# A change to a kernel

A Trainium2 kernel in Tile for eight cores. Each change is traced through the code before it is run; then its result is given, and at the end why.

## The inputs

From the reference program:

~~~python
D_MODEL = 1024
BATCH = 1
SEQ = 256
DEPTH = 2
HEAD_DIM = 64
SWA_Q_HEADS = 8
SWA_KV_HEADS = 2
SWA_WINDOW = 128
SWA_BLOCK = 128
MOBA_HEADS = 8
MOBA_BLOCK = 256
MOBA_TOPK = 3
MOBA_Q_CHUNK = 128
GLA_HEADS = 4
GLA_DK = 64
GLA_DV = 128
GLA_GATE_RANK = 16
GLA_GATE_TEMP = 16.0
GLA_CHUNK = 64
N_BRANCH = 3
SWA_OUT_W = SWA_Q_HEADS * HEAD_DIM
MOBA_OUT_W = MOBA_HEADS * HEAD_DIM
GLA_OUT_W = GLA_HEADS * GLA_DV
D_FF = 2816
N_EXPERTS = 8
TOP_K = 2
D_FF_EXPERT = 1408
RMS_EPS = 1e-6
N_DENSE = (DEPTH + 1) // 2
N_MOE = DEPTH // 2
IN_WIDTHS = (SWA_Q_HEADS * HEAD_DIM, SWA_KV_HEADS * HEAD_DIM, SWA_KV_HEADS * HEAD_DIM,
             MOBA_HEADS * HEAD_DIM, MOBA_HEADS * HEAD_DIM, MOBA_HEADS * HEAD_DIM,
             GLA_HEADS * GLA_DK, GLA_HEADS * GLA_DK, GLA_HEADS * GLA_DV, GLA_HEADS * GLA_DV,
             GLA_GATE_RANK, N_BRANCH * D_MODEL)
IN_TOTAL = sum(IN_WIDTHS)
kernel_name = 'hybrid_swa_moba_gla_moe_block'
_drawn_inputs = setup_float32
def setup_float32(seed: int = 0) -> dict:
    key = jax.random.key(0)
    ks = jax.random.split(key, 20)
    f32 = jnp.float32
    def nrm(k, shape, scale):
        return jax.random.normal(k, shape, f32) * scale
    def gain(k, shape):
        return 1.0 + 0.02 * jax.random.normal(k, shape, f32)
    return {
        'x': nrm(ks[0], (BATCH, SEQ, D_MODEL), 1.0),
        'norm1_g': gain(ks[1], (DEPTH, D_MODEL)),
        'w_in': nrm(ks[2], (DEPTH, D_MODEL, IN_TOTAL), D_MODEL ** -0.5),
        'swa_sinks': nrm(ks[3], (DEPTH, SWA_Q_HEADS), 0.5),
        'gla_w_gate': nrm(ks[4], (DEPTH, GLA_GATE_RANK, GLA_HEADS * GLA_DK), GLA_GATE_RANK ** -0.5),
        'gla_b_gate': nrm(ks[5], (DEPTH, GLA_HEADS * GLA_DK), 0.1),
        'gla_norm_g': gain(ks[6], (DEPTH, GLA_OUT_W)),
        'w_branch_a': nrm(ks[7], (DEPTH, SWA_OUT_W, D_MODEL), SWA_OUT_W ** -0.5),
        'w_branch_b': nrm(ks[8], (DEPTH, MOBA_OUT_W, D_MODEL), MOBA_OUT_W ** -0.5),
        'w_branch_c': nrm(ks[9], (DEPTH, GLA_OUT_W, D_MODEL), GLA_OUT_W ** -0.5),
        'w_o': nrm(ks[10], (DEPTH, D_MODEL, D_MODEL), D_MODEL ** -0.5),
        'norm2_g': gain(ks[11], (DEPTH, D_MODEL)),
        'ffn_w_gate': nrm(ks[12], (N_DENSE, D_MODEL, D_FF), D_MODEL ** -0.5),
        'ffn_w_up': nrm(ks[13], (N_DENSE, D_MODEL, D_FF), D_MODEL ** -0.5),
        'ffn_w_down': nrm(ks[14], (N_DENSE, D_FF, D_MODEL), D_FF ** -0.5),
        'moe_router': nrm(ks[15], (N_MOE, D_MODEL, N_EXPERTS), D_MODEL ** -0.5),
        'moe_w_gate': nrm(ks[16], (N_MOE, N_EXPERTS, D_MODEL, D_FF_EXPERT), D_MODEL ** -0.5),
        'moe_w_up': nrm(ks[17], (N_MOE, N_EXPERTS, D_MODEL, D_FF_EXPERT), D_MODEL ** -0.5),
        'moe_w_down': nrm(ks[18], (N_MOE, N_EXPERTS, D_FF_EXPERT, D_MODEL), D_FF_EXPERT ** -0.5),
        'final_norm_g': gain(ks[19], (D_MODEL,)),
    }
def setup_float32(seed=0):
    import zlib
    import numpy as np
    out = dict(_drawn_inputs(seed))
    spreads = {}
    factors = {}
    for name, (base, spread) in spreads.items():
        noise = np.random.default_rng([zlib.crc32(name.encode()), seed]).standard_normal(out[name].shape)
        drawn = base * np.exp(spread * noise) if base else spread * noise
        out[name] = jnp.asarray(drawn.astype(out[name].dtype))
    for name, factor in factors.items():
        out[name] = (out[name] * factor).astype(out[name].dtype)
    return out
def setup_inputs():
    return {k: jnp.asarray(v).astype(jnp.bfloat16) for k, v in setup_float32(0).items()}
~~~

## The kernel

This version passes the check below. Parts that the changes do not touch are left out, as marked.

~~~python
from concourse import mybir
import concourse.bass as bass
BF = mybir.dt.bfloat16
HF = mybir.dt.float16
F32 = mybir.dt.float32
U32 = mybir.dt.uint32
AF = mybir.ActivationFunctionType
ALU = mybir.AluOpType
AX = mybir.AxisListType
GROUPS = [list(range(8))]
CORES = ("core_a", "core_b", "hbm")
NEG = -1.0e30
EPS = 1e-6
# ... lines 14 to 26 left out
def kernel(tc, ins, outs):
# ... lines 28 to 30 left out
    with contextlib.ExitStack() as es:
        cp = es.enter_context(tc.sbuf_pool(name="consts", bufs=1))
# ... lines 33 to 35 left out
        wps = es.enter_context(tc.psum_pool(name="warm", bufs=1)).tile([128, 512], F32, name="wps")
        K(tc, nc, ins, out, cp, wp, ap, pp, wps).run()
class Acts:
# ... lines 39 to 42 left out
    def st(self, b, k):
        return self.flat[:, k, b * 128:(b + 1) * 128]
class K:
    def __init__(self, tc, nc, ins, out, cp, wp, ap, pp, wps):
        self.wps = wps
        self.tc, self.nc, self.ins, self.out = tc, nc, ins, out
        self.cp, self.wp, self.ap, self.pp = cp, wp, ap, pp
    def ps(self, name, dt=F32):
        n = 512 if dt == F32 else 1024
        return self.pp.tile([128, n], dt, name=name, tag="ps")
    def at(self, shape, dt, name, bufs=1):
        return self.ap.tile(shape, dt, name=name, tag=name, bufs=bufs)
    def after(self, dma, inst):
        if inst is None:
            return dma
        self.tc.add_manual_dep(
            dma.ins, inst.ins.name,
            mybir.DependencyInfo(mybir.DependencyClass.Sync, mybir.DependencyReason.DATA),
            reason="pace weight loads",
        )
        return dma
    def warm(self, n, after):
# ... lines 65 to 86 stand in the diff
        g.memset(self.tri[:], 1.0)
        g.affine_select(out=self.tri[:], in_=self.tri[:], compare_op=ALU.is_ge, fill=0.0,
                        base=0, pattern=[[1, 128]], channel_multiplier=-1)
        g.memset(self.tri[0:64, 64:128], 0.0)
        self.su = cp.tile([128, 128], BF, name="su")
        g.memset(self.su[:], 1.0)
        g.affine_select(out=self.su[:], in_=self.su[:], compare_op=ALU.is_gt, fill=0.0,
                        base=0, pattern=[[-1, 128]], channel_multiplier=1)
        g.memset(self.su[64:128, 0:64], 0.0)
        self.ones = cp.tile([128, 128], BF, name="ones")
# ... lines 97 to 107 stand in the diff
                        base=0, pattern=[[1, 128]], channel_multiplier=-1)
        self.mask = cp.tile([128, 384], BF, name="mask")
        g.memset(self.mask[:], 0.0)
# ... lines 111 to 113 left out
        pv = nc.vector.partition_id()
        nc.vector.tensor_copy(out=self.mask[:, 128:256], in_=bank[:, bass.ds(pv // 4, 1), :])
        self.iota8 = cp.tile([128, 8], F32, name="iota8")
        for e in range(8):
# ... lines 118 to 125 stand in the diff
        self.nsink = cp.tile([128, 2, 2], F32, name="nsink")
# ... lines 127 to 157 stand in the diff
        s = pid // 4
        r2 = pid // 2
        kb0 = 512 + r2 * 64 + s * 256 + s * pid * 128 - s * r2 * 64
        ko1 = kb0 + s * 64
        vo0 = kb0 + 128 + s * 384
        vo1 = ko1 + 128 + s * 384
        odd = pid % 2
        wi = ins["w_in"]
        def ld(c, n, off):
            self.after(nc.sync.dma_start(
                out=w[:, :, c:c + n], in_=wi[l, :, off].rearrange("(k p) f -> p k f", p=128)), after)
# ... lines 169 to 177 stand in the diff
        ld(576, 64, bass.ds(vo1, 64))
        ld(640, 64, bass.ds(3328 + pid * 64, 64))
        return w
    def load_gates(self, l, after=None):
        nc, pid = self.nc, self.pid
        w = self.wp.tile([128, 8, 384], BF, name=f"wgt{l}", tag="wgt")
        for b in range(3):
            self.after(nc.sync.dma_start(
                out=w[:, :, b * 128:(b + 1) * 128],
                in_=self.ins["w_in"][l, :, bass.ds(3856 + b * 1024 + pid * 128, 128)].rearrange("(k p) f -> p k f", p=128)), after)
        return w
    def load_branch(self, l, after=None):
        nc, ins = self.nc, self.ins
        wab = self.wp.tile([128, 8, 128], BF, name=f"wab{l}", tag="wab")
        wc = self.wp.tile([64, 8, 128], BF, name=f"wc{l}", tag="wc")
        wo = self.wp.tile([128, 1024], BF, name=f"wo{l}", tag="wo")
        self.after(nc.sync.dma_start(out=wab[:, 0:4, :], in_=ins["w_branch_a"][l].rearrange("(k p) f -> p k f", p=128)), after)
        self.after(nc.sync.dma_start(out=wab[:, 4:8, :], in_=ins["w_branch_b"][l].rearrange("(k p) f -> p k f", p=128)), after)
        self.after(nc.sync.dma_start(out=wc[:], in_=ins["w_branch_c"][l].rearrange("(k p) f -> p k f", p=64)), after)
        self.after(nc.sync.dma_start(out=wo[:], in_=ins["w_o"][l]), after)
        return wab, wc, wo
    def load_ffn_gu(self, after=None):
        nc, ins = self.nc, self.ins
# ... lines 201 to 208 left out
    def load_ffn_d(self, after=None):
        nc, ins = self.nc, self.ins
        d = self.wp.tile([128, 3, 1024], BF, name="ffd")
        self.after(nc.sync.dma_start(out=d[:, 0:2, :], in_=ins["ffn_w_down"][0, 0:256].rearrange("(k p) f -> p k f", p=128)), after)
        self.after(nc.sync.dma_start(out=d[0:96, 2, :], in_=ins["ffn_w_down"][0, 256:352]), after)
        return d
    def load_moe_rows(self, t, w, ks, after=None):
        for k in ks:
            self.after(self.nc.sync.dma_start(
                out=t[:, k:k + 1, :], in_=self.ins[w][0, 0, k * 128:(k + 1) * 128].rearrange("(k p) f -> p k f", p=128)), after)
    def load_x(self):
        nc = self.nc
        xt = self.at([128, 2, 1024], BF, "xt")
        nc.sync.dma_start(out=xt[:, 0, :], in_=self.ins["x"][0, 0:128, :])
        nc.scalar.dma_start(out=xt[:, 1, :], in_=self.ins["x"][0, 128:256, :])
        self.xt = xt
    def first_norm(self):
        nc = self.nc
# ... lines 227 to 232 stand in the diff
        rstd = self.at([128, 2], F32, "rstd0")
        nc.scalar.activation(out=rstd[:], in_=ss[:], func=AF.Sqrt, scale=1.0 / 1024, bias=self.eps[:])
        nc.vector.reciprocal(out=rstd[:], in_=rstd[:])
        xn = self.ap.tile([128, 2, 1024], HF, name="xn", tag="parts", bufs=2)
        for b in range(2):
            nc.vector.tensor_scalar(out=xn[:, b, :], in0=xt[:, b, :], scalar1=rstd[:, b:b + 1], scalar2=None, op0=ALU.mult)
        hT = self.at([128, 8, 256], HF, "hflat", bufs=2)
        for q in range(4):
            pt = self.ps(f"xT{q}", HF)
            pv = pt[:, 0:512].rearrange("p (k t) -> p k t", k=2)
            for j in range(2):
                for b in range(2):
                    k = 2 * q + j
                    nc.tensor.transpose(pv[:, j, b * 128:(b + 1) * 128], xn[:, b, k * 128:(k + 1) * 128], self.idh[:])
            for j in range(2):
                k = 2 * q + j
                if q % 2 == 0:
                    nc.scalar.activation(out=hT[:, k, :], in_=pv[:, j, :], func=AF.Copy, scale=self.gains[:, k:k + 1])
# ... lines 251 to 260 stand in the diff
        xs = self.at([128, 8, 32], F32, "xs", bufs=2)
        nc.vector.tensor_copy(out=xs[:].rearrange("p k t -> p (k t)"), in_=pt[:, 0:256])
        return xs
    def featmm(self, out, w, c0, n, hT):
        last = None
        for k in range(8):
            last = self.nc.tensor.matmul(out, lhsT=w[:, k, c0:c0 + n], rhs=hT.mv(k), start=k == 0, stop=k == 7)
# ... lines 268 to 301 stand in the diff
        for b in range(2):
            T.matmul(pb[:, 256 + b * 64:320 + b * 64], lhsT=self.su[:], rhs=gl[:, b, 0:64], start=True, stop=True)
# ... lines 304 to 313 stand in the diff
            pss.append(s)
            hs = slice(64 * h, 64 * h + 64)
# ... lines 316 to 383 stand in the diff
            vs = slice(128 + 64 * h, 192 + 64 * h)
# ... lines 385 to 412 stand in the diff
        csrc = self.at([64, 256], HF, "csrc")
# ... lines 414 to 431 stand in the diff
            p = self.ps(f"pbr{b}")
            if b < 2:
                for k in range(4):
                    i = T.matmul(p[:, 0:256], lhsT=wab[:, 4 * b + k, :], rhs=oall[:, 4 * b + k, :], start=k == 0, stop=k == 3)
                    first = first or i
            else:
                for k in range(8):
                    T.matmul(p[:, 0:256], lhsT=wc[:, k, :], rhs=call[:, k, :], start=k == 0, stop=k == 7)
            zt = self.at([128, 256], F32, f"z{b}")
            V.scalar_tensor_tensor(out=zt[:], in0=tg[b][:], scalar=1.0, in1=p[:, 0:256], op0=ALU.add, op1=ALU.mult)
            z.append(zt)
            if b == 1:
                V.tensor_tensor(out=z[0][:], in0=z[0][:], in1=z[1][:], op=ALU.add)
        y = self.at([128, 256], HF, "y")
        V.tensor_tensor(out=y[:], in0=z[0][:], in1=z[2][:], op=ALU.add)
        parts = self.at([128, 8, 8, 32], HF, "parts", bufs=2)
        self.partials(parts, [(wo[:].unsqueeze(1), 0, 128, y[:])])
        return parts, first
    def partials(self, parts, terms, scale=0.5):
        nc = self.nc
        for j in range(4):
            p = self.ps(f"pp{j}")
            for h in range(2):
                kb = 2 * j + h
                for i, (w, f, n, a) in enumerate(terms):
                    last = nc.tensor.matmul(p[:, h * 256:(h + 1) * 256], lhsT=w[0:n, f, kb * 128:(kb + 1) * 128], rhs=a,
                                     start=i == 0, stop=i == len(terms) - 1)
# ... lines 459 to 470 stand in the diff
        self.exchange(recv[:], parts[:].rearrange("p s k t -> p s (k t)"), rearrange="R p S f -> S p R f")
        pr = self.ps("pr")
        for r in range(8):
            T.matmul(pr[:, 0:256], lhsT=self.idh[:], rhs=recv[:, r, :], start=r == 0, stop=r == 7)
        xn = self.at([128, 8, 32], F32, "xs", bufs=2)
        V.tensor_tensor(out=xn[:].rearrange("p k t -> p (k t)"), in0=xs[:].rearrange("p k t -> p (k t)"), in1=pr[:, 0:256], op=ALU.add)
        sq = self.at([128, 8, 32], BF, "sq")
        S.activation(out=sq[:], in_=xn[:], func=AF.Square)
        pq = self.ps("pq")
# ... lines 480 to 490 stand in the diff
        if last:
            return h
        hT = self.at([128, 8, 8, 32], HF, "hT", bufs=2)
        self.exchange(hT[:].rearrange("p r k t -> p r (k t)"), h[:].rearrange("p k t -> p (k t)"), repeat="R p f -> S p R f")
        flat = None
        if relayout:
# ... lines 497 to 503 stand in the diff
        acts = []
        first = None
        nt = len(widths)
        act = self.at([128, nt, 256], HF, f"act{nt}")
        for i, n in enumerate(widths):
            p = self.ps("pgu")
            f, _ = self.featmm(p[0:n, 0:256], g, i * 128, n, hT)
# ... lines 511 to 518 stand in the diff
            acts.append((i, n, act[0:n, i, :]))
        return acts, first
    def route(self, hT, wr):
        nc = self.nc
        V, S, T = nc.vector, nc.scalar, nc.tensor
        pl = self.ps("plog")
        for b in range(2):
            for k in range(8):
                T.matmul(pl[:, b * 8:b * 8 + 8], lhsT=hT.st(b, k), rhs=wr[:, k, :], start=k == 0, stop=k == 7)
        lg = self.at([128, 2, 8], F32, "lg")
        V.tensor_copy(out=lg[:].rearrange("p b e -> p (b e)"), in_=pl[:, 0:16])
# ... lines 530 to 535 left out
        V.tensor_copy(out=idf[:], in_=i8[:, :, 0:2])
        pr = self.at([128, 2, 2], F32, "prr")
        V.tensor_tensor(out=pr[:, :, 1], in0=m8[:, :, 1], in1=m8[:, :, 0], op=ALU.subtract)
        S.activation(out=pr[:, :, 1], in_=pr[:, :, 1], func=AF.Exp)
        V.tensor_scalar(out=pr[:, :, 0], in0=pr[:, :, 1], scalar1=1.0, scalar2=None, op0=ALU.add)
        V.reciprocal(out=pr[:, :, 0], in_=pr[:, :, 0])
        V.tensor_tensor(out=pr[:, :, 1], in0=pr[:, :, 1], in1=pr[:, :, 0], op=ALU.mult)
        V.scalar_tensor_tensor(out=pr[:], in0=idf[:], scalar=self.pidf[:], in1=pr[:], op0=ALU.is_equal, op1=ALU.mult)
        c = self.at([128, 2], F32, "comb")
        V.tensor_tensor(out=c[:], in0=pr[:, :, 0], in1=pr[:, :, 1], op=ALU.add)
        return c
    def run(self):
# ... lines 548 to 586 stand in the diff
        for b in range(2):
            nc.vector.tensor_scalar(out=dg[:, b, :], in0=self.ident[:], scalar1=c[:, b:b + 1], scalar2=None, op0=ALU.mult)
            nc.tensor.matmul(pc[:, b * 128:(b + 1) * 128], lhsT=self.ones[:], rhs=dg[:, b, :], start=True, stop=True)
        cb = self.at([128, 256], F32, "cb")
        nc.vector.tensor_copy(out=cb[:], in_=pc[:, 0:256])
        p0 = self.ps("pdummy")
        f1 = nc.tensor.matmul(p0[:, 0:8], lhsT=hT.st(0, 0), rhs=wr[:, 0, :], start=True, stop=True)
        self.load_moe_rows(mu, "moe_w_up", range(4, 8), f1)
# ... lines 595 to 601 stand in the diff
            nc.tensor.transpose(pf[0:32, k * 128:(k + 1) * 128], h[:, k, :], self.idh[:])
        fs = self.at([32, 1024], BF, "fs")
        nc.scalar.activation(out=fs[:, 0:512], in_=pf[0:32, 0:512], func=AF.Copy)
        nc.vector.tensor_copy(out=fs[:, 512:1024], in_=pf[0:32, 512:1024])
        fa = self.wp.tile([32, 8, 1024], BF, name="fa", tag="win")
        self.exchange(fa[:], fs[:], repeat="R p f -> S p R f")
        nc.sync.dma_start(out=self.out[0].rearrange("(r t) d -> t r d", t=32), in_=fa[:])
~~~

## The check

Each version is built for the chip and then run in the instruction-level simulator with its race detector on. The run must end, and the outputs must be finite and agree with the reference within bounds. A version can fail by a data race, a semaphore race, a deadlock, NaN or inf, wrong values, a read of memory that it has not written, or a refusal by the build. The simulator fills memory that was never written with NaN and refuses most reads of bytes that still belong to an earlier tile. Tile gives a tile its slot at its first write; tiles of one tag take their slots in the order in which the code first writes them, while other ready work may be reordered; a deadlock over slots is found when the kernel is built. The race detector takes semaphore waits and drains, with what follows from them, as order. Queue order serves between TensorE's matmuls and transposes, except in the row-tile case below; on another engine it does not order a compute instruction's write after an earlier compute instruction's read, whatever the distance. It also counts as data races, when nothing orders them, two engines on one PSUM bank and 32-partition quadrant, reads included; two matmuls from different row tiles of one tiling mode into one bank and quadrant; and two Pool instructions in which different Q7 cores both read or both write the same 16 partitions, the cores being counted from each operand's start partition. A wait on an engine's compute instruction covers its earlier compute instructions. Most reads of SBUF or PSUM bytes last written under another tensor's name are refused, padding included.

## Change 1, to the kernel above

~~~diff
--- before.py
+++ after.py
@@ -65,22 +65,28 @@
         with self.tc.issue_after(after.ins):
             for _ in range(n):
                 self.nc.tensor.matmul(self.wps[:], lhsT=self.wide[:, 0:128], rhs=self.wide[:], start=True, stop=True)
-    def preload_sqrt(self):
-        j = self.at([128, 1], F32, "sqj", bufs=2)
-        self.nc.scalar.activation(out=j[:], in_=self.eps[:], func=AF.Sqrt)
+    def preload(self, func, after):
+        with self.tc.issue_after(after.ins):
+            j = self.at([128, 1], F32, "sqj", bufs=2)
+            self.nc.scalar.activation(out=j[:], in_=self.eps[:], func=func)
     def exchange(self, dst, src, **kw):
         with self.tc.collective(replica_groups=GROUPS, shared_outs=[dst], sems=1) as cc:
             inc = cc.remote_dma_broadcast_einops(dst, src, remote_sem=cc.sems[0], **kw)
             cc.wait_inc(cc.sems[0], inc, acquire=[dst])
-    def consts(self):
+    def consts0(self):
         nc, cp = self.nc, self.cp
         g = nc.gpsimd
+        self.eps = cp.tile([128, 1], F32, name="eps")
+        nc.vector.memset(self.eps[:], EPS)
         self.ident = cp.tile([128, 128], BF, name="ident")
         g.memset(self.ident[:], 0.0)
         g.affine_select(out=self.ident[:], in_=self.ident[:], compare_op=ALU.not_equal, fill=1.0,
                         base=0, pattern=[[-1, 128]], channel_multiplier=1)
         self.idh = cp.tile([128, 128], HF, name="idh")
         g.tensor_copy(out=self.idh[:], in_=self.ident[:])
+    def consts(self):
+        nc, cp = self.nc, self.cp
+        g = nc.gpsimd
         self.wide = cp.tile([128, 512], BF, name="wide")
         g.memset(self.wide[:], 0.0)
         self.tri = cp.tile([128, 128], BF, name="tri")
@@ -97,11 +103,9 @@
         g.memset(self.ones[:], 1.0)
         self.mhalf = cp.tile([128, 2], F32, name="mhalf")
         g.memset(self.mhalf[:], -0.5)
-        self.eps = cp.tile([128, 1], F32, name="eps")
-        g.memset(self.eps[:], EPS)
         self.sgn = cp.tile([128, 1], F32, name="sgn")
-        g.memset(self.sgn[0:64, :], 1.0 / 16)
-        g.memset(self.sgn[64:128, :], -1.0 / 16)
+        g.memset(self.sgn[0:64, :], -1.0 / 16)
+        g.memset(self.sgn[64:128, :], 1.0 / 16)
         bank = cp.tile([128, 2, 128], BF, name="bank")
         g.memset(bank[:], 0.0)
         g.affine_select(out=bank[:, 0, :], in_=bank[:, 0, :], compare_op=ALU.is_gt, fill=NEG,
@@ -118,8 +122,7 @@
             g.memset(self.iota8[:, e:e + 1], float(e))
         self.pidf = cp.tile([128, 1], F32, name="pidf")
         nc.vector.tensor_copy(out=self.pidf[:], in_=self.iota8[:, bass.ds(pv, 1)])
-        sraw = cp.tile([128, 2, 8], BF, name="sraw")
-        nc.scalar.dma_start(out=sraw[:], in_=self.ins["swa_sinks"][:, :].partition_broadcast(128))
+        sraw = self.sraw
         sb = cp.tile([128, 2, 16], F32, name="sb")
         g.memset(sb[:], -NEG)
         nc.vector.tensor_scalar(out=sb[:, :, 0:8], in0=sraw[:], scalar1=-1.0, scalar2=None, op0=ALU.mult)
@@ -127,31 +130,42 @@
         nc.vector.tensor_copy(out=self.nsink[:], in_=sb[:, :, bass.ds(pv * 2, 2)])
     def small_loads(self):
         nc, cp, ins = self.nc, self.cp, self.ins
-        graw = cp.tile([40, 128], BF, name="graw")
-        nc.scalar.dma_start(out=graw[0:16, :], in_=ins["norm1_g"].rearrange("l (k p) -> (l k) p", p=128))
-        nc.scalar.dma_start(out=graw[16:32, :], in_=ins["norm2_g"].rearrange("l (k p) -> (l k) p", p=128))
-        nc.scalar.dma_start(out=graw[32:40, :], in_=ins["final_norm_g"].rearrange("(k p) -> k p", p=128))
-        self.graw = graw
+        self.g1 = cp.tile([16, 128], BF, name="g1")
+        nc.scalar.dma_start(out=self.g1[:], in_=ins["norm1_g"].rearrange("l (k p) -> (l k) p", p=128))
+        self.g2 = cp.tile([24, 128], BF, name="g2")
+        self.sraw = cp.tile([128, 2, 8], BF, name="sraw")
+    def small_loads2(self):
+        nc, ins = self.nc, self.ins
+        nc.sync.dma_start(out=self.sraw[:], in_=ins["swa_sinks"][:, :].partition_broadcast(128))
+        nc.sync.dma_start(out=self.g2[0:16, :], in_=ins["norm2_g"].rearrange("l (k p) -> (l k) p", p=128))
+        nc.sync.dma_start(out=self.g2[16:24, :], in_=ins["final_norm_g"].rearrange("(k p) -> k p", p=128))
     def gains_t(self):
         nc = self.nc
+        self.gains = self.cp.tile([128, 40], F32, name="gains")
         pg = self.ps("pgains", BF)
-        nc.tensor.transpose(pg[:, 0:40], self.graw[:], self.ident[0:40, 0:40])
-        self.gains = self.cp.tile([128, 40], F32, name="gains")
-        nc.vector.tensor_copy(out=self.gains[:], in_=pg[:, 0:40])
+        nc.tensor.transpose(pg[:, 0:16], self.g1[:], self.ident[0:16, 0:16])
+        nc.vector.tensor_copy(out=self.gains[:, 0:16], in_=pg[:, 0:16])
+    def gains_t2(self):
+        nc = self.nc
+        pg = self.ps("pgains2", BF)
+        nc.tensor.transpose(pg[:, 0:24], self.g2[:], self.ident[0:24, 0:24])
+        nc.vector.tensor_copy(out=self.gains[:, 16:40], in_=pg[:, 0:24])
+    def gla_loads(self):
+        nc, cp, ins, pid = self.nc, self.cp, self.ins, self.pid
+        head = pid // 2
+        self.wraw = cp.tile([17, 2, 64], BF, name="wraw")
+        nc.sync.dma_start(out=self.wraw[0:16, :, :], in_=ins["gla_w_gate"][:, :, bass.ds(head * 64, 64)].rearrange("l r d -> r l d"))
+        nc.sync.dma_start(out=self.wraw[16:17, :, :], in_=ins["gla_b_gate"][:, bass.ds(head * 64, 64)].unsqueeze(0))
+    def gla_loads2(self):
+        nc, cp, ins, pid = self.nc, self.cp, self.ins, self.pid
+        self.gnr = cp.tile([128, 2, 64], BF, name="gnr")
+        nc.sync.dma_start(out=self.gnr[:], in_=ins["gla_norm_g"][:, bass.ds(pid * 64, 64)].partition_broadcast(128))
     def gla_small(self):
-        nc, cp, ins = self.nc, self.cp, self.ins
-        pid = self.pid_act
-        head = pid // 2
-        wraw = cp.tile([17, 2, 64], BF, name="wraw")
-        nc.scalar.dma_start(out=wraw[0:16, :, :], in_=ins["gla_w_gate"][:, :, bass.ds(head * 64, 64)].rearrange("l r d -> r l d"))
-        nc.scalar.dma_start(out=wraw[16:17, :, :], in_=ins["gla_b_gate"][:, bass.ds(head * 64, 64)].unsqueeze(0))
+        nc, cp = self.nc, self.cp
         self.wgate = cp.tile([17, 2, 2, 64], BF, name="wgate")
-        nc.gpsimd.tensor_copy(out=self.wgate[:], in_=wraw[:].unsqueeze(2).to_broadcast([17, 2, 2, 64]))
-        gnr = cp.tile([128, 2, 64], BF, name="gnr")
-        src = ins["gla_norm_g"][:, bass.ds(pid * 64, 64)]
-        nc.scalar.dma_start(out=gnr[:], in_=src.partition_broadcast(128))
+        nc.gpsimd.tensor_copy(out=self.wgate[:], in_=self.wraw[:].unsqueeze(2).to_broadcast([17, 2, 2, 64]))
         self.gnh = cp.tile([128, 2, 64], F32, name="gnh")
-        nc.vector.tensor_scalar(out=self.gnh[:], in0=gnr[:], scalar1=0.5, scalar2=None, op0=ALU.mult)
+        nc.gpsimd.tensor_scalar(out=self.gnh[:], in0=self.gnr[:], scalar1=0.5, scalar2=None, op0=ALU.mult)
     def load_win(self, l, after=None):
         nc, ins, pid = self.nc, self.ins, self.pid
         w = self.wp.tile([128, 8, 720], BF, name=f"win{l}", tag="win")
@@ -169,9 +183,13 @@
         ld(704, 16, slice(3840, 3856))
         ld(256, 64, bass.ds(2304 + r2 * 64, 64))
         ld(320, 64, bass.ds(2560 + r2 * 64, 64))
+        if l == 0:
+            self.gla_loads()
         ld(0, 128, bass.ds(pid * 128 + s * 256, 128))
         ld(128, 64, bass.ds(kb0, 64))
         ld(192, 64, bass.ds(ko1, 64))
+        if l == 0:
+            self.gla_loads2()
         ld(384, 64, bass.ds(2816 + pid * 64, 64))
         ld(448, 64, bass.ds(2816 + pid * 64 + 64 - odd * 128, 64))
         ld(512, 64, bass.ds(vo0, 64))
@@ -227,6 +245,8 @@
         xt = self.xt
         junk = self.ap.tile([128, 2, 1024], BF, name="junk", tag="recv", bufs=2)
         ss = self.at([128, 2], F32, "ss0")
+        j = self.at([128, 1], F32, "sqj", bufs=2)
+        nc.scalar.activation(out=j[:], in_=self.eps[:], func=AF.Sqrt)
         nc.scalar.activation(out=junk[:, 0, :], in_=xt[:, 0, :], func=AF.Square, accum_out=ss[:, 0:1])
         nc.vector.scalar_tensor_tensor(out=junk[:, 1, :], in0=xt[:, 1, :], scalar=1.0, in1=xt[:, 1, :],
                                        op0=ALU.mult, op1=ALU.mult, accum_out=ss[:, 1:2])
@@ -251,10 +271,12 @@
                 else:
                     nc.vector.tensor_scalar(out=hT[:, k, :], in0=pv[:, j, :], scalar1=self.gains[:, k:k + 1], scalar2=None, op0=ALU.mult)
         return Acts(flat=hT)
-    def own_residual(self):
-        nc = self.nc
+    def load_own(self):
         xr = self.at([32, 1024], BF, "xr")
-        nc.sync.dma_start(out=xr[:], in_=self.ins["x"][0, bass.ds(self.pid * 32, 32), :])
+        self.nc.sync.dma_start(out=xr[:], in_=self.ins["x"][0, bass.ds(self.pid * 32, 32), :])
+        return xr
+    def own_residual(self, xr):
+        nc = self.nc
         pt = self.ps("xrT", BF)
         for k in range(8):
             nc.tensor.transpose(pt[:, k * 32:(k + 1) * 32], xr[:, k * 128:(k + 1) * 128], self.ident[0:32, 0:32])
@@ -268,34 +290,32 @@
             if k == 0:
                 first = last
         return first, last
-    def attention(self, l, hT, w):
+    def attention(self, l, hT, w, wgt):
+        with self.tc.manual_schedule(engines={mybir.EngineType.PE, mybir.EngineType.Activation, mybir.EngineType.DVE}):
+            return self.attention_body(l, hT, w, wgt)
+    def attention_body(self, l, hT, w, wgt):
         nc = self.nc
         V, S, T = nc.vector, nc.scalar, nc.tensor
-        pcg = self.ps("pcg")
+        pcg = self.ps("pcgz")
         first, _ = self.featmm(pcg[0:16, 0:256], w, 704, 16, hT)
         cgT = self.at([32, 256], HF, "cgT")
         nc.gpsimd.memset(cgT[:], 1.0)
         V.tensor_copy(out=cgT[0:16, :], in_=pcg[0:16, 0:256])
         pcqk = self.ps("pcqk")
         self.featmm(pcqk[:, 0:256], w, 256, 128, hT)
-        pz = self.ps("pz")
-        for b in range(2):
-            T.matmul(pz[:, b * 128:(b + 1) * 128], lhsT=cgT[0:17, b * 128:(b + 1) * 128],
+        for b in range(2):
+            T.matmul(pcg[:, 256 + b * 128:384 + b * 128], lhsT=cgT[0:17, b * 128:(b + 1) * 128],
                      rhs=self.wgate[:, l, :, :], start=True, stop=True)
-        az = self.at([128, 256], F32, "az")
-        S.activation(out=az[:], in_=pz[:, 0:256], func=AF.Abs)
-        S.activation(out=az[:], in_=az[:], func=AF.Exp, scale=-1.0)
-        S.activation(out=az[:], in_=az[:], func=AF.Ln, bias=1.0)
         gl = self.at([128, 2, 128], HF, "gl")
-        V.scalar_tensor_tensor(out=gl[:].rearrange("p b d -> p (b d)"), in0=pz[:, 0:256], scalar=0.0, in1=az[:],
-                               op0=ALU.min, op1=ALU.subtract)
-        pqk = self.ps("pqk")
+        S.activation(out=gl[:].rearrange("p b d -> p (b d)"), in_=pcg[:, 256:512], func=AF.Softplus, scale=-1.0)
+        pq = self.ps("pq_")
+        pk = self.ps("pk_")
         qT = self.at([128, 256], HF, "qT")
         kT = self.at([128, 256], HF, "kT")
-        self.featmm(pqk[:, 0:256], w, 0, 128, hT)
-        self.featmm(pqk[:, 256:512], w, 128, 128, hT)
-        S.activation(out=qT[:], in_=pqk[:, 0:256], func=AF.Copy, scale=0.125)
-        V.tensor_copy(out=kT[:], in_=pqk[:, 256:512])
+        self.featmm(pq[:, 0:256], w, 0, 128, hT)
+        S.activation(out=qT[:], in_=pq[:, 0:256], func=AF.Copy, scale=0.125)
+        self.featmm(pk[:, 0:256], w, 128, 128, hT)
+        V.tensor_copy(out=kT[:], in_=pk[:, 0:256])
         pb = self.ps("pb")
         for b in range(2):
             T.matmul(pb[:, b * 128:(b + 1) * 128], lhsT=gl[:, b, :], rhs=self.tri[:], start=True, stop=True)
@@ -304,10 +324,25 @@
         eb = self.at([128, 256], F32, "eb")
         S.activation(out=eb[:], in_=pb[:, 0:256], func=AF.Exp, scale=self.sgn[:])
         e3 = self.at([128, 2, 64], F32, "e3")
-        S.activation(out=e3[:].rearrange("p b d -> p (b d)"), in_=pb[:, 256:384], func=AF.Exp, scale=1.0 / 16)
+        S.activation(out=e3[:].rearrange("p b d -> p (b d)"), in_=pb[:, 256:384], func=AF.Exp, scale=-1.0 / 16)
+        ptm = []
+        def tokmm(b):
+            p = self.ps(f"ptm{b}")
+            ptm.append(p)
+            for k in range(8):
+                T.matmul(p[:, 0:384], lhsT=hT.st(b, k), rhs=w[:, k, 320:704], start=k == 0, stop=k == 7)
+        kdec = self.at([128, 2, 64], HF, "kdec")
+        vv = self.at([128, 2, 256], HF, "vv")
         P = self.at([128, 2, 384], HF, "P")
         nmax = self.at([128, 2, 2], F32, "nmax")
         den = self.at([128, 2, 2], F32, "den")
+        esk = self.at([128, 2, 2], F32, "esk")
+        qin = self.at([64, 256], F32, "qin")
+        kin = self.at([64, 256], F32, "kin")
+        tokmm(0)
+        V.scalar_tensor_tensor(out=qin[:], in0=pcqk[0:64, 0:256], scalar=0.125, in1=eb[0:64, :], op0=ALU.mult, op1=ALU.mult)
+        V.tensor_tensor(out=kin[:], in0=pcqk[64:128, 0:256], in1=eb[64:128, :], op=ALU.mult)
+        S.activation(out=vv[:, 0, :], in_=ptm[0][:, 64:320], func=AF.Copy)
         pss = []
         for h in range(2):
             s = self.ps(f"score{h}")
@@ -316,68 +351,66 @@
             T.matmul(s[:, 0:384], lhsT=self.ident[:], rhs=self.mask[:], start=True, stop=False, skip_group_check=True)
             T.matmul(s[:, 0:128], lhsT=qT[hs, 0:128], rhs=kT[hs, 0:128], start=False, stop=False, skip_group_check=True)
             T.matmul(s[:, 128:384], lhsT=qT[hs, 128:256], rhs=kT[hs, :], start=False, stop=True, skip_group_check=True)
-            V.tensor_reduce(out=nmax[:, h, 0:1], in_=s[:, 0:128], axis=AX.X, op=ALU.max, negate=True)
-            V.tensor_reduce(out=nmax[:, h, 1:2], in_=s[:, 128:384], axis=AX.X, op=ALU.max, negate=True)
-        ptm = []
-        for b in range(2):
-            p = self.ps(f"ptm{b}")
-            ptm.append(p)
-            for k in range(8):
-                T.matmul(p[:, 0:384], lhsT=hT.st(b, k), rhs=w[:, k, 320:704], start=k == 0, stop=k == 7)
-        nsk = self.nsink[:, l, :].unsqueeze(2).to_broadcast([128, 2, 2])
-        V.tensor_tensor(out=nmax[:], in0=nmax[:], in1=nsk, op=ALU.min)
-        esk = self.at([128, 2, 2], F32, "esk")
-        V.tensor_tensor(out=esk[:], in0=nmax[:], in1=nsk, op=ALU.subtract)
+        tokmm(1)
+        pa = self.ps("pa")
+        for b in range(2):
+            T.matmul(pa[:, b * 128:(b + 1) * 128], lhsT=kin[:, b * 128:(b + 1) * 128], rhs=qin[:, b * 128:(b + 1) * 128],
+                     start=True, stop=True)
         for h in range(2):
+            nsk = self.nsink[:, l, h:h + 1].to_broadcast([128, 2])
+            V.tensor_reduce(out=nmax[:, h, 0:1], in_=pss[h][:, 0:128], axis=AX.X, op=ALU.max, negate=True)
+            V.tensor_reduce(out=nmax[:, h, 1:2], in_=pss[h][:, 128:384], axis=AX.X, op=ALU.max, negate=True)
+            V.tensor_tensor(out=nmax[:, h, :], in0=nmax[:, h, :], in1=nsk, op=ALU.min)
+            V.tensor_tensor(out=esk[:, h, :], in0=nmax[:, h, :], in1=nsk, op=ALU.subtract)
             S.activation(out=P[:, h, 0:128], in_=pss[h][:, 0:128], func=AF.Exp, bias=nmax[:, h, 0:1], accum_out=den[:, h, 0:1])
             S.activation(out=P[:, h, 128:384], in_=pss[h][:, 128:384], func=AF.Exp, bias=nmax[:, h, 1:2], accum_out=den[:, h, 1:2])
-        S.activation(out=esk[:], in_=esk[:], func=AF.Exp)
-        V.tensor_tensor(out=den[:], in0=den[:], in1=esk[:], op=ALU.add)
-        V.reciprocal(out=den[:], in_=den[:])
-        for h in range(2):
-            V.tensor_scalar(out=P[:, h, 0:128], in0=P[:, h, 0:128], scalar1=den[:, h, 0:1], scalar2=None, op0=ALU.mult)
-            V.tensor_scalar(out=P[:, h, 128:384], in0=P[:, h, 128:384], scalar1=den[:, h, 1:2], scalar2=None, op0=ALU.mult)
-        qin = self.at([64, 256], F32, "qin")
-        kin = self.at([64, 256], F32, "kin")
-        V.scalar_tensor_tensor(out=qin[:], in0=pcqk[0:64, 0:256], scalar=0.125, in1=eb[0:64, :], op0=ALU.mult, op1=ALU.mult)
-        V.tensor_tensor(out=kin[:], in0=pcqk[64:128, 0:256], in1=eb[64:128, :], op=ALU.mult)
-        kdec = self.at([128, 2, 64], HF, "kdec")
-        vv = self.at([128, 2, 256], HF, "vv")
-        for b in range(2):
-            V.tensor_tensor(out=kdec[:, b, :], in0=ptm[b][:, 0:64], in1=e3[:, b, :], op=ALU.mult)
-            S.activation(out=vv[:, b, :], in_=ptm[b][:, 64:320], func=AF.Copy)
-        pa = self.ps("pa")
-        for b in range(2):
-            T.matmul(pa[:, b * 128:(b + 1) * 128], lhsT=kin[:, b * 128:(b + 1) * 128], rhs=qin[:, b * 128:(b + 1) * 128],
-                     start=True, stop=True)
+            S.activation(out=esk[:, h, :], in_=esk[:, h, :], func=AF.Exp)
+            if h == 0:
+                V.tensor_tensor(out=kdec[:, 0, :], in0=ptm[0][:, 0:64], in1=e3[:, 0, :], op=ALU.mult)
+        S.activation(out=vv[:, 1, :], in_=ptm[1][:, 64:320], func=AF.Copy)
+        V.tensor_tensor(out=kdec[:, 1, :], in0=ptm[1][:, 0:64], in1=e3[:, 1, :], op=ALU.mult)
         am = self.at([128, 2, 128], HF, "am")
         V.tensor_tensor(out=am[:], in0=pa[:, 0:256].rearrange("p (b t) -> p b t", b=2),
                         in1=self.tri[:].unsqueeze(1).to_broadcast([128, 2, 128]), op=ALU.mult)
-        pus = [self.ps("pu"), self.ps("pu1")]
-        pu = [pus[0][0:64, 0:128], pus[1][0:64, 0:128], pus[0][0:64, 128:256]]
+        pu = [pa[0:64, 256:384], pb[0:64, 384:512], pa[0:64, 384:512]]
         for n in range(3):
             rs_ = slice((n % 2) * 64, (n % 2) * 64 + 64)
             T.matmul(pu[n], lhsT=kdec[rs_, n // 2, :], rhs=vv[rs_, n // 2, 0:128], start=True, stop=True)
         st = self.at([64, 3, 128], F32, "st")
         S.activation(out=st[:, 0, :], in_=pu[0], func=AF.Copy)
-        for n in (1, 2):
-            V.scalar_tensor_tensor(out=st[:, n, :], in0=st[:, n - 1, :], scalar=eb[0:64, 64 * n + 63:64 * n + 64],
-                                   in1=pu[n], op0=ALU.mult, op1=ALU.add)
-        th = self.at([128, 2, 64], F32, "th")
-        rs = self.at([128, 2, 64], F32, "rs")
-        for b in range(2):
-            S.activation(out=th[:, b, :], in_=ptm[b][:, 320:384], func=AF.Tanh, scale=0.5)
-            V.scalar_tensor_tensor(out=rs[:, b, :], in0=th[:, b, :], scalar=1.0, in1=ptm[b][:, 320:384], op0=ALU.add, op1=ALU.mult)
-        nc.gpsimd.tensor_tensor(out=rs[:], in0=rs[:], in1=self.gnh[:, l, :].unsqueeze(1).to_broadcast([128, 2, 64]), op=ALU.mult)
+        po = self.ps("po")
         pT = self.ps("pT", HF)
+        PT = self.at([128, 2, 3, 128], HF, "PT")
+        PTf = PT[:].rearrange("p h j q -> p (h j q)")
         for h in range(2):
+            V.tensor_tensor(out=den[:, h, :], in0=den[:, h, :], in1=esk[:, h, :], op=ALU.add)
+            V.reciprocal(out=den[:, h, :], in_=den[:, h, :])
+            V.tensor_scalar(out=P[:, h, 0:128], in0=P[:, h, 0:128], scalar1=den[:, h, 0:1], scalar2=None, op0=ALU.mult)
+            V.tensor_scalar(out=P[:, h, 128:384], in0=P[:, h, 128:384], scalar1=den[:, h, 1:2], scalar2=None, op0=ALU.mult)
             for j in range(3):
                 c = (h * 3 + j) * 128
                 T.transpose(pT[:, c:c + 128], P[:, h, j * 128:(j + 1) * 128], self.idh[:])
-        PT = self.at([128, 2, 3, 128], HF, "PT")
-        PTf = PT[:].rearrange("p h j q -> p (h j q)")
-        V.tensor_copy(out=PTf[:, 0:384], in_=pT[:, 0:384])
-        S.activation(out=PTf[:, 384:768], in_=pT[:, 384:768], func=AF.Copy)
+            if h == 0:
+                for n in (1, 2):
+                    V.scalar_tensor_tensor(out=st[:, n, :], in0=st[:, n - 1, :], scalar=eb[0:64, 64 * n + 63:64 * n + 64],
+                                           in1=pu[n], op0=ALU.mult, op1=ALU.add)
+        for b in range(2):
+            T.matmul(po[:, b * 128:(b + 1) * 128], lhsT=am[:, b, :], rhs=vv[:, b, 0:128], start=True, stop=False, skip_group_check=True)
+            for n in (2 * b, 2 * b + 1):
+                if n:
+                    r0 = (n % 2) * 64
+                    T.matmul(po[r0:r0 + 64, b * 128:(b + 1) * 128], lhsT=qin[:, 64 * n:64 * n + 64], rhs=st[:, n - 1, :],
+                             start=False, stop=True, skip_group_check=True)
+        S.activation(out=PTf[:, 0:384], in_=pT[:, 0:384], func=AF.Copy)
+        V.tensor_copy(out=PTf[:, 384:768], in_=pT[:, 384:768])
+        th = self.at([128, 2, 64], F32, "th")
+        rs = self.at([128, 2, 64], F32, "rs")
+        gs = self.at([128, 2], F32, "gs")
+        gj = self.at([128, 2, 128], BF, "gj")
+        for b in range(2):
+            S.activation(out=gj[:, b, :], in_=po[:, b * 128:(b + 1) * 128], func=AF.Square, accum_out=gs[:, b:b + 1])
+        for b in range(2):
+            S.activation(out=th[:, b, :], in_=ptm[b][:, 320:384], func=AF.Tanh, scale=0.5)
         pab = self.ps("pab")
         for h in range(2):
             o = pab[64 * h:64 * h + 64, :]
@@ -385,28 +418,21 @@
             T.matmul(o[:, 0:128], lhsT=vv[:, 0, vs], rhs=PT[:, h, 0, :], start=True, stop=True, skip_group_check=True)
             T.matmul(o[:, 128:256], lhsT=vv[:, 0, vs], rhs=PT[:, h, 1, :], start=True, stop=False, skip_group_check=True)
             T.matmul(o[:, 128:256], lhsT=vv[:, 1, vs], rhs=PT[:, h, 2, :], start=False, stop=True, skip_group_check=True)
+        V.tensor_scalar(out=gs[:], in0=gs[:], scalar1=1.0 / 128, scalar2=EPS, op0=ALU.mult, op1=ALU.add)
+        nc.gpsimd.tensor_tensor(out=gs[:], in0=gs[:], in1=self.mhalf[:], op=ALU.pow)
         osrc = self.at([128, 256], HF, "osrc")
         V.tensor_copy(out=osrc[:], in_=pab[:, 0:256])
         oall = self.at([128, 8, 256], HF, "oall")
         self.exchange(oall[:], osrc[:], repeat="R p f -> S p R f")
-        po = self.ps("po")
-        for b in range(2):
-            T.matmul(po[:, b * 128:(b + 1) * 128], lhsT=am[:, b, :], rhs=vv[:, b, 0:128], start=True, stop=False, skip_group_check=True)
-            for n in (2 * b, 2 * b + 1):
-                if n:
-                    r0 = (n % 2) * 64
-                    T.matmul(po[r0:r0 + 64, b * 128:(b + 1) * 128], lhsT=qin[:, 64 * n:64 * n + 64], rhs=st[:, n - 1, :],
-                             start=False, stop=True, skip_group_check=True)
-        gs = self.at([128, 2], F32, "gs")
-        gj = self.at([128, 2, 128], BF, "gj")
-        for b in range(2):
-            S.activation(out=gj[:, b, :], in_=po[:, b * 128:(b + 1) * 128], func=AF.Square, accum_out=gs[:, b:b + 1])
-        V.tensor_scalar(out=gs[:], in0=gs[:], scalar1=1.0 / 128, scalar2=EPS, op0=ALU.mult, op1=ALU.add)
-        nc.gpsimd.tensor_tensor(out=gs[:], in0=gs[:], in1=self.mhalf[:], op=ALU.pow)
+        for b in range(2):
+            V.scalar_tensor_tensor(out=rs[:, b, :], in0=th[:, b, :], scalar=1.0, in1=ptm[b][:, 320:384], op0=ALU.add, op1=ALU.mult)
+            V.tensor_tensor(out=rs[:, b, :], in0=rs[:, b, :], in1=self.gnh[:, l, :], op=ALU.mult)
         oc = self.at([128, 2, 64], HF, "oc")
         for b in range(2):
             V.scalar_tensor_tensor(out=oc[:, b, :], in0=po[:, b * 128:b * 128 + 64], scalar=gs[:, b:b + 1], in1=rs[:, b, :],
                                    op0=ALU.mult, op1=ALU.mult)
+        pg = [self.ps("pg0")]
+        self.featmm(pg[0][:, 0:256], wgt, 0, 128, hT)
         pcT = self.ps("pcT", HF)
         for b in range(2):
             T.transpose(pcT[0:64, b * 128:(b + 1) * 128], oc[:, b, :], self.idh[:])
@@ -414,18 +440,19 @@
         S.activation(out=csrc[:], in_=pcT[0:64, 0:256], func=AF.Copy)
         call = self.at([64, 8, 256], HF, "call")
         self.exchange(call[:], csrc[:], repeat="R p f -> S p R f")
-        return oall, call, first
-    def mix(self, l, hT, wgt, wbr, oall, call):
+        tg = []
+        for b in range(3):
+            if b:
+                pg.append(self.ps(f"pg{b}"))
+                self.featmm(pg[b][:, 0:256], wgt, b * 128, 128, hT)
+            t = self.at([128, 256], F32, f"tg{b}")
+            S.activation(out=t[:], in_=pg[b][:, 0:256], func=AF.Tanh, scale=0.5)
+            tg.append(t)
+        return oall, call, tg, first
+    def mix(self, l, tg, wbr, oall, call):
         nc = self.nc
         V, S, T = nc.vector, nc.scalar, nc.tensor
         wab, wc, wo = wbr
-        tg = []
-        for b in range(3):
-            p = self.ps(f"pg{b}")
-            self.featmm(p[:, 0:256], wgt, b * 128, 128, hT)
-            t = self.at([128, 256], F32, f"tg{b}")
-            S.activation(out=t[:], in_=p[:, 0:256], func=AF.Tanh, scale=0.5)
-            tg.append(t)
         z = []
         first = None
         for b in range(3):
@@ -459,12 +486,12 @@
             o = parts[:, :, 2 * j:2 * j + 2, :].rearrange("p s k t -> p k s t")
             i_ = p[:].rearrange("p (k s t) -> p k s t", k=2, t=32)
             if j % 2 == 0:
-                nc.scalar.activation(out=o, in_=i_, func=AF.Copy, scale=scale)
+                ev = nc.scalar.activation(out=o, in_=i_, func=AF.Copy, scale=scale)
             else:
                 nc.vector.tensor_scalar(out=o, in0=i_, scalar1=scale, scalar2=None, op0=ALU.mult)
-        self.preload_sqrt()
-        self.warm(16, last)
-    def reduce_norm(self, parts, xs, gi, last=False, relayout=False):
+        self.preload(AF.Sqrt, ev)
+        self.warm(6, last)
+    def reduce_norm(self, parts, xs, gi, last=False, relayout=False, nxt=AF.Silu):
         nc = self.nc
         V, S, T = nc.vector, nc.scalar, nc.tensor
         recv = self.at([128, 8, 256], HF, "recv", bufs=2)
@@ -480,11 +507,13 @@
         for k in range(8):
             self.lastmm = T.matmul(pq[:, 0:32], lhsT=self.ones[:], rhs=sq[:, k, :], start=k == 0, stop=k == 7)
         if not last:
-            self.warm(20, self.lastmm)
+            self.warm(8, self.lastmm)
         xg = self.at([128, 8, 32], F32, "xg")
         V.tensor_tensor(out=xg[:], in0=xn[:], in1=self.gains[:, gi * 8:gi * 8 + 8].unsqueeze(2).to_broadcast([128, 8, 32]), op=ALU.mult)
         sd = self.at([128, 32], F32, "sd")
-        S.activation(out=sd[:], in_=pq[:, 0:32], func=AF.Sqrt, scale=1.0 / 1024, bias=self.eps[:])
+        sq_i = S.activation(out=sd[:], in_=pq[:, 0:32], func=AF.Sqrt, scale=1.0 / 1024, bias=self.eps[:])
+        if not last:
+            self.preload(nxt, sq_i)
         V.reciprocal(out=sd[:], in_=sd[:])
         h = self.at([128, 8, 32], HF, "hsh", bufs=2)
         V.tensor_tensor(out=h[:], in0=xg[:], in1=sd[:].unsqueeze(1).to_broadcast([128, 8, 32]), op=ALU.mult)
@@ -497,7 +526,7 @@
             flat = self.at([128, 8, 256], HF, "hflat", bufs=2)
             fv = flat[:].rearrange("p k (r t) -> p r k t", t=32)
             for half in range(2):
-                V.tensor_copy(out=fv[:, 4 * half:4 * half + 4], in_=hT[:, 4 * half:4 * half + 4])
+                self.lasth = V.tensor_copy(out=fv[:, 4 * half:4 * half + 4], in_=hT[:, 4 * half:4 * half + 4])
         return Acts(flat=flat, sh=hT), xn
     def glu(self, hT, g, u, widths, extra=None):
         nc = self.nc
@@ -511,8 +540,7 @@
             first = first or f
             self.featmm(p[0:n, 256:512], u, i * 128, n, hT)
             t = self.at([128, 256], F32, "glut", bufs=3)
-            nc.scalar.activation(out=t[0:n, :], in_=p[0:n, 0:256], func=AF.Tanh, scale=0.5)
-            nc.vector.scalar_tensor_tensor(out=t[0:n, :], in0=t[0:n, :], scalar=1.0, in1=p[0:n, 0:256], op0=ALU.add, op1=ALU.mult)
+            nc.scalar.activation(out=t[0:n, :], in_=p[0:n, 0:256], func=AF.Silu)
             if extra is not None:
                 nc.gpsimd.tensor_tensor(out=t[0:n, :], in0=t[0:n, :], in1=extra[0:n, :], op=ALU.mult)
             nc.vector.tensor_tensor(out=act[0:n, i, :], in0=t[0:n, :], in1=p[0:n, 256:512], op=ALU.mult)
@@ -548,39 +576,43 @@
         nc = self.nc
         self.load_x()
         self.pid = nc.sync.partition_id()
-        self.pid_act = nc.scalar.partition_id()
         self.small_loads()
+        self.consts0()
+        w0 = self.load_win(0)
+        with self.tc.high_priority():
+            self.gains_t()
+            hT = self.first_norm()
+        self.small_loads2()
         self.consts()
-        w0 = self.load_win(0)
         self.gla_small()
-        self.gains_t()
-        hT = self.first_norm()
         wgt0 = self.load_gates(0)
-        xs = self.own_residual()
         br0 = self.load_branch(0)
-        oall, call, _ = self.attention(0, hT, w0)
-        parts, m0 = self.mix(0, hT, wgt0, br0, oall, call)
+        xr = self.load_own()
+        oall, call, tg, _ = self.attention(0, hT, w0, wgt0)
+        xs = self.own_residual(xr)
+        self.gains_t2()
+        parts, m0 = self.mix(0, tg, br0, oall, call)
         gu = self.load_ffn_gu(m0)
         hT, xs = self.reduce_norm(parts, xs, 2)
         acts, f0 = self.glu(hT, gu[0], gu[1], [128, 128, 96])
         fd = self.load_ffn_d(f0)
         w1 = self.load_win(1, f0)
         parts = self.at([128, 8, 8, 32], HF, "parts", bufs=2)
-        self.partials(parts, [(fd, i, n, a) for i, n, a in acts])
-        hT, xs = self.reduce_norm(parts, xs, 1, relayout=True)
+        self.partials(parts, [(fd, i, n, a) for i, n, a in acts], scale=1.0)
+        hT, xs = self.reduce_norm(parts, xs, 1, relayout=True, nxt=AF.Softplus)
         mg = self.wp.tile([128, 8, 1408], BF, name="mg")
         mu = self.wp.tile([128, 8, 1408], BF, name="mu")
         md = self.wp.tile([128, 11, 1024], BF, name="md")
         wr = self.wp.tile([128, 8, 8], BF, name="wr")
-        oall, call, a1 = self.attention(1, hT, w1)
-        wgt1 = self.load_gates(1, a1)
+        wgt1 = self.load_gates(1, self.lasth)
+        oall, call, tg, a1 = self.attention(1, hT, w1, wgt1)
         br1 = self.load_branch(1, a1)
         with nc.allow_non_contiguous_dma("router columns"):
             self.after(nc.sync.dma_start(out=wr[:], in_=self.ins["moe_router"][0].rearrange("(k p) e -> p k e", p=128)), a1)
         self.load_moe_rows(mg, "moe_w_gate", range(8), a1)
-        parts, m1 = self.mix(1, hT, wgt1, br1, oall, call)
+        parts, m1 = self.mix(1, tg, br1, oall, call)
         self.load_moe_rows(mu, "moe_w_up", range(4), m1)
-        hT, xs = self.reduce_norm(parts, xs, 3, relayout=True)
+        hT, xs = self.reduce_norm(parts, xs, 3, relayout=True, nxt=AF.Exp)
         c = self.route(hT, wr)
         dg = self.at([128, 2, 128], BF, "dg")
         pc = self.ps("pcb")
@@ -595,7 +627,7 @@
         self.load_moe_rows(md, "moe_w_down", range(11), f1)
         acts, _ = self.glu(hT, mg, mu, [128] * 11, extra=cb)
         parts = self.at([128, 8, 8, 32], HF, "parts", bufs=2)
-        self.partials(parts, [(md, i, n, a) for i, n, a in acts])
+        self.partials(parts, [(md, i, n, a) for i, n, a in acts], scale=1.0)
         h = self.reduce_norm(parts, xs, 4, last=True)
         pf = self.ps("pf", HF)
         for k in range(8):
~~~

### Trace

1. The hunks in order.
 - `preload(func, after)` replaces `preload_sqrt`, tag `sqj`, bufs 2.
 - `consts0` holds `eps` (now a VectorE memset), `ident` and `idh`. `sgn` swaps its signs.
 - `sraw` is allocated in `small_loads`. `graw` [40,128] is split into `g1` [16,128] and `g2` [24,128], with two transposes.
 - `wraw` and `gnr` move to the sync queue, inside `load_win(0)`. `gnh` moves to Pool.
 - `first_norm` gains a Sqrt preload. `load_own` is split from `own_residual`.
 - Attention runs under `manual_schedule` for PE, ACT and DVE. pz moves into bank `pcgz`, Softplus replaces Abs/Exp/Ln, q and k get separate banks, `pu` goes into the spare columns of `pa` and `pb`, softmax is done per head, and `po` comes earlier. The gate matmuls and `tg` move here from `mix`.
 - `partials` and `reduce_norm` get preloads and fewer warm matmuls. `lasth` is recorded. `glu` uses Silu, with scale 1.0.
 - `run` is reordered, and `load_gates(1)` is paced on `lasth`.

2. Gains columns. `g1` holds 16 rows, norm1 for l=0 and l=1, so columns 0:8 and 8:16. `g2[0:16]` is norm2 and `g2[16:24]` is the final gain, copied to `gains[:, 16:40]`. The readers are gi=2 (16:24), gi=1 (8:16), gi=3 (24:32) and gi=4 (32:40), the same layout as before. `first_norm` reads columns 0:8. `gains_t2()` is traced before `mix(0)` and so before the first gi=2 read. The transposes have even counts, 16 and 24, from an even column, so each 2-byte pair fills an aligned word.

3. Are moved constants written before they are read? `first_norm` needs `eps`, `idh` and `gains`, and `consts0` and `gains_t` precede it. `sraw` is filled in `small_loads2()`, ahead of `consts()`, which reads it. `wraw` rows 0:16 and row 16 are both loaded in `gla_loads`, and `gnr` in `gla_loads2`, both through `load_win(0)`, ahead of `gla_small()`. The offsets use `self.pid`, the sync engine's value, on sync DMAs. `wide` and `ones` are first used after `consts()`. Every read has its writer.

4. Pool operands. `gnh` is a one-input `tensor_scalar` from SBUF to SBUF, starting at partition 0, so core k stays on its own 16 partitions. The `sgn` memsets keep their partitions. No Pool operand is PSUM.

5. Is the sign of the gate kept? The old `gl` was min(z,0) − ln(1+e^−|z|) = ln σ(z). The new one is softplus(−z) = −ln σ(z). `eb` now uses −1/16 on partitions 0:64 and +1/16 on 64:128, and `e3` uses −1/16. All three results equal the old ones. `gl` feeds only the `tri` and `su` matmuls, so no use keeps the old sign.

6. Silu. The old value was (tanh(p/2)+1)·p = 2·silu(p), halved by scale 0.5. Now it is silu(p) with `scale=1.0` in both the dense and the MoE `partials`. `mix` still has tanh+1 and the default 0.5. `rs` keeps tanh+1 with `gnh` at half. The factors agree.

7. Bank `pcgz`. The first group writes `pcg[0:16, 0:256]`, VectorE copies it to `cgT`, and only then can the K=17 matmuls that read `cgT` write columns 256:512. Their `start=True` clears bits, not data. Softplus reads 256:512 after both. The earlier group is complete, so no partial sum is lost, and the data dependence keeps VectorE and PE apart in time.

8. Do the `pu` regions collide or cross row tiles? `pa` is 0:256 from `kin`, K=64 at partition 0. `pu[0]` and `pu[2]` use `kdec[0:64]`, also row tile 0, in `pa` 256:512. `pu[1]` uses `kdec[64:128]`, row tile 64, in `pb` 384:512, where the earlier writers were K=128 matmuls, a different mode. So no bank sees two row tiles of one mode. `am` reads `pa` before `pu` is traced. ScalarE reads `pu[0]` and VectorE reads `pu[2]` in that bank, and bank-level tracking orders the engines. `pb` was read at 0:384 by `eb` and `e3` before `pu[1]` is written.

9. Accumulation in `po`. For b=0, the am matmul starts and n=1 adds to rows 64:128. For b=1, a new start clears the bits after b=0 is finished, then n=2 and n=3 add. The bits on 128:256 were set by the b=1 start in all quadrants. The scores keep the mask, 0:128, 128:384 sequence in separate banks per head, with row tile 0 for h=0 and 64 for h=1.

10. Can the fixed order deadlock over the `ps` slots? The pool's count is on a left-out line; 8 banks less `wps` leave at most 7. First writes run `pcgz, pcqk, pq_, pk_, pb, ptm0, score0, score1, ptm1, pa, pT, po, pab, pg0, pcT, pg1, pg2`.
 - At `score1`, `pcgz` ended with Softplus, `pq_` with `qT`, and `pk_` with `kT`, all traced before.
 - At `pa`, those live are `pb, ptm0, score0, score1, ptm1, pa`: six, `pcqk` having ended at `kin`.
 - At `pT`, the h=0 and h=1 Exps have ended both scores, leaving `pb, ptm0, ptm1, pa, pT`: five. `po` makes six.
 - At `pab`, `pa` and `pb` ended with `st` for n=2, so there are `ptm0, ptm1, pT, po, pab`: five. By `pg0`, `pT` and `pab` are read. `pcT` follows `oc`, which ended `po`.
 The peak is six. Every release needed comes earlier in program order, so three in-order queues with forward dependences form no cycle for seven slots.

11. Softmax per head. `nsk` is [128,1] broadcast to [128,2]; `nmax[:, h, :]` is min with it and `esk` is the difference, then Exp. `den[:, h, :]` receives both accumulator outputs before the add. `P` is scaled before its transposes. `kdec[:, 0]` and `kdec[:, 1]`, and `vv[:, 0]` and `vv[:, 1]`, are all written before `pu` and `po`. `pT` uses 768 × 2 = 1536 bytes of 2048.

12. `P^T` evacuation and `rs`. ScalarE and VectorE both read the `pT` bank; bank tracking serializes them. `rs` takes `th` from SBUF and one PSUM input, and then `gnh` in SBUF, both from partition 0. `gs` passes ACT, DVE, Pool and DVE by data dependences. Where an engine reads its own result, the pipeline drain would not suffice, but these are tracked dependences with semaphores.

13. Pacing. `ev` is the j=2 ACT evacuation and `sq_i` an ACT instruction; both edges point backwards. `lasth` is set by the second `reduce_norm` (`relayout=True`) before `load_gates(1, self.lasth)`. The slot of `wgt` is held by `wgt0`, whose last reader is `pg2` in layer 0, long before. `wab`, `wc` and `wo` wait on `mix(0)`, also earlier. The exchanges keep one order on all cores, `oall` and then `call`.

14. Is Softplus available? The Trainium skill lists Silu by name but elides the rest; for Softplus it does not say. A function missing from the active set gives garbage, but a table load is normally placed before each activation. The functions used need fewer than eight sets. No printed line contradicts it. Space shrinks slightly: `az` is dropped, 1 KiB.

15. Weighing. No fault was found. The riskiest new access is `pu[1]` in `pb`, in a different row tile from `pu[0]`; it is closed by `pu = [pa[0:64, 256:384], pb[0:64, 384:512], pa[0:64, 384:512]]`. What remains is Softplus support and the unseen pool count. The forecast is a pass.

Verdict before the run: it passes the check (chance of passing: 77 in 100).

### Result

The version passed the check.

## Why change 1 passed

A near version read memory that it had not written, or went out of bounds:

~~~text
concourse.bass_interp.WorkerFailure: Worker process crashed during simulation: 1 (exit code 1), 2 (exit code 1), 3 (exit code 1), 4 (exit code 1), 5 (exit code 1), 6 (exit code 1), 7 (exit code 1), 8 (exit code 1)
Worker 1 raised RuntimeError: Attempt to read data for sbuf tensor sraw_118 (id: 9) accessed memory that's uninitialized
(The other workers' errors are in this exception's `raised`, and on stderr.)
~~~

From that version to this one:

~~~diff
--- before.py
+++ after.py
@@ -583,6 +583,6 @@
             self.gains_t()
             hT = self.first_norm()
+        self.small_loads2()
         self.consts()
-        self.small_loads2()
         self.gla_small()
         wgt0 = self.load_gates(0)
~~~

The risky place is the split of `sraw` into three parts. `small_loads` only makes the tile (`self.sraw = cp.tile(...)`). `small_loads2` holds its one writer, `nc.sync.dma_start(out=self.sraw[:], ...)`. `consts` reads it in the `tensor_scalar` with `in0=sraw[:]` that fills `sb[:, :, 0:8]`. Tile draws a read-after-write dependence only to a write that the code issues before the read. Here `self.small_loads2()` stands directly above `self.consts()` in `run`, so the VectorE read waits for the DMA.

The near version has the same two calls the other way round. Its read of `sraw` is traced with no earlier write, so nothing makes it wait, and the later DMA is at most a write after that read. All eight workers crashed, and Worker 1's message names `sraw_118` as "uninitialized". The message does not name the reading instruction, but `consts` is the only printed reader. `small_loads2` also fills `g2`, whose reader `gains_t2()` comes later in either order, so the swap leaves it intact. The deciding rule, that the writer must be traced before the reader, comes from Tile's tracking of accesses in the order of the code; the message confirms the unwritten read.

The trace in hindsight. Step 3 decided it: `sraw` "is filled in `small_loads2()`, ahead of `consts()`", the very order that the near version breaks. Step 10 has two false counts. "`po` makes six": `po` is first written after the loop, when `st` has ended `pa` and `pb`, so `ptm0, ptm1, pT, po` are live, four. At `pab`, "`ptm0, ptm1, pT, po, pab`: five": both `PTf` copies stand before it and end `pT`, so four. The peak of six, at `pa`, stands. Step 10 rested on the left-out pool count, and step 14 guessed at Softplus and the number of table sets; the pass settles both for the build and simulator, not for the chip. Step 15 ranked `pu[1]` as riskiest and passed over `sraw`.

To carry over. When a change separates a tile's creation, its loading DMA and its reader into different methods, check in the calling function that the loading call is traced before the reading call, since Tile orders a read only behind writes already issued.
